# A change to a kernel

A Trainium2 kernel in raw Bass. Each change is traced through the code before it is run; then its result is given, and at the end why.

## The inputs

From the reference program:

~~~python
D_MODEL = 1024
BATCH = 1
SEQ = 512
DEPTH = 4
DEC_BATCH = 8
DEC_SEQ = 1
PAST_LEN = 512
PAGE_SIZE = 128
N_MIXERS = 3
N_RET_LAYERS = (DEPTH + 2) // 3
N_POOL_LAYERS = (DEPTH + 1) // 3
N_DSA_LAYERS = DEPTH // 3
RET_HEADS = 4
RET_KEY_DIM = D_MODEL // RET_HEADS
RET_VAL_DIM = 2 * RET_KEY_DIM
RET_CHUNK = 128
RET_IN = 2 * RET_HEADS * RET_KEY_DIM + 2 * RET_HEADS * RET_VAL_DIM
POOL_WINDOWS = (2, 4, 8, 16)
POOL_GROUP_DIM = D_MODEL // len(POOL_WINDOWS)
POOL_HIST = max(POOL_WINDOWS) - 1
ATTN_HEADS = 8
ATTN_HEAD_DIM = D_MODEL // ATTN_HEADS
IDX_HEADS = 4
IDX_DIM = 64
IDX_SCALE = (IDX_HEADS ** -0.5) * (IDX_DIM ** -0.5)
TOPK_MAX = 256
DSA_Q_BLOCK = 16
DSA_IN = 3 * D_MODEL + IDX_HEADS * IDX_DIM + IDX_DIM + IDX_HEADS
FFN_DIM = -(-8 * D_MODEL // (3 * 256)) * 256
ROPE_THETA = 10000.0
LN_EPS = 1e-5
DEEPNORM_ALPHA = (2.0 * DEPTH) ** 0.25
DEEPNORM_BETA = (8.0 * DEPTH) ** -0.25
kernel_name = "hybrid_retention_pool_dsa_decoder_step"
def setup_inputs(seed: int = 0) -> dict:
    key = jax.random.key(seed)
    ks = jax.random.split(key, 24)
    n_pages = PAST_LEN // PAGE_SIZE
    n_used = DEC_BATCH * n_pages
    n_phys = n_used + (n_used + 3) // 4
    def nrm(k, shape, scale):
        return jax.random.normal(k, shape, F32) * scale
    hv = RET_HEADS * RET_VAL_DIM
    return {
        "x_prompt": nrm(ks[0], (BATCH, SEQ, D_MODEL), 1.0),
        "x_sample": nrm(ks[1], (DEC_BATCH, DEC_SEQ, D_MODEL), 1.0),
        "state_ret": nrm(ks[2], (N_RET_LAYERS, DEC_BATCH, RET_HEADS, RET_KEY_DIM, RET_VAL_DIM), 0.5),
        "state_pool": nrm(ks[3], (N_POOL_LAYERS, DEC_BATCH, POOL_HIST, D_MODEL), 1.0),
        "cache_k": nrm(ks[4], (N_DSA_LAYERS, n_phys, PAGE_SIZE, ATTN_HEADS, ATTN_HEAD_DIM), 1.0),
        "cache_v": nrm(ks[5], (N_DSA_LAYERS, n_phys, PAGE_SIZE, ATTN_HEADS, ATTN_HEAD_DIM), 1.0),
        "cache_kidx": nrm(ks[6], (N_DSA_LAYERS, n_phys, PAGE_SIZE, IDX_DIM), 1.0),
        "page_table": jax.random.permutation(ks[7], n_phys)[:n_used].reshape(DEC_BATCH, n_pages).astype(jnp.int32),
        "ret_w_in": nrm(ks[8], (N_RET_LAYERS, D_MODEL, RET_IN), D_MODEL ** -0.5),
        "ret_norm_g": 1.0 + nrm(ks[9], (N_RET_LAYERS, hv), 0.02),
        "ret_w_out": nrm(ks[10], (N_RET_LAYERS, hv, D_MODEL), hv ** -0.5 * DEEPNORM_BETA),
        "pool_w_grp": nrm(ks[11], (N_POOL_LAYERS, len(POOL_WINDOWS), POOL_GROUP_DIM, POOL_GROUP_DIM),
                          POOL_GROUP_DIM ** -0.5 * DEEPNORM_BETA),
        "pool_scale": 1.0 + nrm(ks[12], (N_POOL_LAYERS, D_MODEL), 0.02),
        "dsa_w_in": nrm(ks[13], (N_DSA_LAYERS, D_MODEL, DSA_IN), D_MODEL ** -0.5),
        "dsa_w_out": nrm(ks[14], (N_DSA_LAYERS, D_MODEL, D_MODEL), D_MODEL ** -0.5 * DEEPNORM_BETA),
        "ffn_w_in": nrm(ks[15], (DEPTH, D_MODEL, 2 * FFN_DIM), D_MODEL ** -0.5),
        "ffn_w_out": nrm(ks[16], (DEPTH, FFN_DIM, D_MODEL), FFN_DIM ** -0.5 * DEEPNORM_BETA),
        "ln_g": 1.0 + nrm(ks[17], (DEPTH, 2, D_MODEL), 0.02),
        "ln_b": nrm(ks[18], (DEPTH, 2, D_MODEL), 0.02),
    }
def setup_inputs(seed=0):
    import zlib
    import numpy as np
    out = dict(_drawn_inputs(seed))
    spreads = {}
    factors = {'ret_norm_g': 8.0, 'pool_scale': 8.0}
    for name, (base, spread) in spreads.items():
        noise = np.random.default_rng([zlib.crc32(name.encode()), seed]).standard_normal(out[name].shape)
        drawn = base * np.exp(spread * noise) if base else spread * noise
        out[name] = __import__('jax').numpy.asarray(drawn.astype(out[name].dtype))
    for name, factor in factors.items():
        out[name] = (out[name] * factor).astype(out[name].dtype)
    return out
~~~

## The kernel

This version passes the check below. Parts that the changes do not touch are left out, as marked.

~~~python
from contextlib import ExitStack
import numpy as np
import concourse.bass as bass
from concourse import mybir
P = 128
D = 1024
DC = D // P
SEQ = 512
NB = 8
T = SEQ + NB
HALF = T // 2
QT = SEQ // P
# ... lines 13 to 19 left out
AH, AD = 8, 128
# ... lines 21 to 40 left out
for _l, _kind in enumerate(("ret", "pool", "dsa", "ret")):
# ... lines 42 to 50 left out
RET = dict(
# ... lines 52 to 57 left out
NORM = dict(stat=3, ln_v=4, ln_sd=1, ln_rs=1, ln_b=1, ln_d=8, ln_e=8, x_n=8, x_hi=8, x_lo=8)
STAT_AT = 300
WIDE = WINDOWS[-1]
NORM_POOL = dict(NORM, x_hi=2, x_lo=2)
HEAD_START = dict(z_add=8, h_lo=2, sil=1, h_raw=1, d_rope=3, o_lo=1, p_lo=1, pv=1, vv_tp=1)
PER = {
    "start": dict(x_tp=8, xs_tp=8, x_t=16, x_hi=8, x_lo=8, x_in=48, const=16 * 3, pages_in=16, tiny_c=2, carried=0, idr=1, **HEAD_START,
                  w_hi=0, w_lo=0, mm=0, w_in0=0, w_in1=0, w_in2=0, w_in3=0),
    "ret": RET,
    "up_a": dict(sil=2, h_raw=2, h_hi=2, h_lo=2), "up_b": dict(sil=2, h_raw=2, h_hi=2, h_lo=2),
    "down_a": dict(z_add=8), "down_b": dict(z_add=8, sq=8, sum_s=8, sum_q=8),
    "sums": dict(sq=8, sum_s=8, sum_q=8),
    "norm": NORM, "norm_pool": NORM_POOL,
    "pool": dict(pl_in=16 * 3, pl_tail=2, pl_hist=2, pl_out=16 * 3, tail_cp=2, w_id=2, w_mm=1, w_cp=1, win=41, d_hi=4, d_lo=4, y_sc=8,
# ... lines 72 to 78 stand in the diff
               vv_hi=2, vv_lo=2, kv_out=128, s_mm=8, s_sc=8, nmx=8, p_exp=8, p_rc=8, p_n=8, p_tp=8, p_hi=8, p_lo=8,
               pv=2, o_hi=2, o_lo=2),
    "past": dict(sp_pick=48, row=10, row_t=1, row_c=1, b64_mm=1, b64=2, qc=8, kmm=8, kr_v=8, pz=1, s64=1, pr=1,
                 sm=2, smx=2, sm_e=1, sm_n=2, pt_t=1, dg=1, pc=1, ov=1, om=1, oh=1, osum=2, o_hi=1, o_lo=1,
                 **{f"kp_in{b}": 32 for b in range(8)}),
    "proj": dict(z_add=8, sq=8, sum_s=8, sum_q=8, rtab_in=16),
    "end": dict(y_tp=8, ys_tp=2, y_cp=5, y_cv=5, y_out=64),
}
SHARED = dict(w_id="p_exp", w_mm="s_mm", w_cp="vv_hi", ki_w="qs", wcol="att", kx_t="att_m", kx_c="att_hi", kx_mm="att_lo", rel="gate_hi", lw="gate_lo",
              sc_mm="gate_m", sc_cp="kn_hi", b64_mm="sf_cp", b64="kt", qi_t="o_ag", qi_c="o_bn", qm="o_mm",
              prodi="o_n", pt_t="ot", om="qk_hi", oh="kn_lo", dg="qk_lo", ov="rope", osum="s_new", sm_e="sg_n", sm_n="sil_g",
              smx="raw_qk", sm="so_mm", pr="st_sc", s64="v_hi")
# ... lines 91 to 106 left out
RET_PLACE = {unit: n for n, unit in enumerate(RET_UNITS)}
class Marks:
    def __init__(self, nc, ctx):
# ... lines 110 to 113 left out
        count, unit = dict.fromkeys(names, 0), 0
        for stage, passes, units in STAGES:
            self.first[stage], self.unit0[stage] = dict(count), unit
# ... lines 117 to 124 left out
    def here(self, stage, i=0):
        per, first = self.per(stage), self.first[stage]
        def at(name, k):
            name = SHARED.get(name, name)
            return self.sem[name], i * per.get(name, 0) + (first[name] + k)
        return at
# ... lines 131 to 177 left out
def prompt_halves():
    return [slice(0, HALF), slice(HALF, T)]
# ... lines 180 to 184 left out
def trunk(nc, A, O):
    with ExitStack() as ctx:
        marks = Marks(nc, ctx)
        S = marks.sem
        V, C, G, M = nc.vector, nc.scalar, nc.gpsimd, nc.tensor
# ... lines 190 to 198 left out
        wf = sb("wf", [P, 11924])
        rtab = sb("rtab", [P, 2, T])
        ident = sb("ident", [P, P])
# ... lines 202 to 208 left out
        ps = ctx.enter_context(nc.psum_tensor("ps", [P, 8, 512], F32))
        def view(buf, start, a, b):
            return buf[:, start:start + a * b].rearrange("p (a b) -> p a b", a=a)
        h_h, h_l = view(rr, 0, FA, T), view(rr, FA * T, FA, T)
        sil, h_raw = view(wf, 4160, 2, T), view(wf, 5200, 2, T)
        sum_s, sum_q = (wf[:, n * T:(n + 1) * T] for n in range(2))
        sq, ln_e = view(wf, 2080, 2, T), view(wf, 2080, DC, T)
# ... lines 216 to 220 left out
        raw, q_f, k_f, sg = view(wf, 0, 4, T), view(wf, 2080, 2, T), view(wf, 3120, 2, T), view(wf, 4160, 4, T)
        mask = wf[:, 6240:6752]
        st = wf[:, 6752:10848].rearrange("p (r d e) -> p r d e", r=4, d=KC)
        sf = view(wf, 10900, KC, RV)
# ... lines 225 to 230 left out
            return [tiny[:, at + j * 4:at + j * 4 + 28:9] for j in range(2)]
        def hc(i, a, b):
            return headc[:, (i % 2) * 16 + a:(i % 2) * 16 + b]
        bn = tiny[:, 0:30].rearrange("p (t s) -> p t s", t=5)
        mv = tiny[:, 30:40].rearrange("p (t s) -> p t s", t=5)
        ve, rs, mhalf = tiny[:, 40:45], tiny[:, 45:50], tiny[:, 50:51]
        lve, lrs = tiny[:, 51:56], tiny[:, 56:61]
        hist, inv, tail = wf[:, 6240:7264], wf[:, 7264:7328], wf[:, 7328:8352]
        win = [view(wf, 8352, 2, SEQ), view(wf, 9376, 2, SEQ)]
        dd, ysc = view(wf, 10400, 2, T), view(wf, 4160, 2, T)
        d_h, d_l = view(rr, 0, DC, T), view(rr, DC * T, DC, T)
# ... lines 242 to 247 stand in the diff
        bias, sc = wf[:, 8320:9600], wf[:, 9600:10752]
        rotm, roti, causal = wf[:, 10752:10880], wf[:, 10880:11008], wf[:, 11008:11136]
        kvs = wf[:, 11136:11392].rearrange("p (w d) -> p w d", w=2)
        qs_d, ks_d, vs_d = (wf[:, 11392 + 64 * n:11456 + 64 * n].rearrange("p (h b) -> p h b", h=AH) for n in range(3))
        qi_h, qi_l = view(rr, 8320, 2, T), view(rr, 9360, 2, T)
        ki_h, ki_l = rr[:, 10400:10920], rr[:, 10920:11440]
        q_h, q_l = view(rr, 0, AH, T), view(rr, AH * T, AH, T)
        qa_h, qa_l, ka_h, ka_l = (rr[:, 8320 + n * T:8840 + n * T] for n in range(4))
        va_h, va_l = view(rr, 10400, QT, P), view(rr, 10912, QT, P)
        p_h, p_l = view(rr, 11424, 2, SEQ), view(rr, 12448, 2, SEQ)
        o_h, o_l = q_h, q_l
        kix_n, kix_s = view(wf, 3624, QT, ID), wf[0:NB, 3880:3944]
        qi_d, ki_d = view(wf, 11584, 2, NB), wf[:, 11600:11608]
# ... lines 261 to 263 left out
        kix = view(wf, 4160, NB * PAGES, ID)
        kiT = rtab[:].rearrange("p a t -> p (a t)")[:, 0:2 * SEQ].rearrange("p (a t) -> p a t", a=2)
        scs, rel = wf[0:NB, 7280:7793], wf[0:32, 7796:8309]
# ... lines 267 to 272 left out
        idx_u, row, part = (wf[0:NB, 4660 + P * n:4660 + P * (n + 1)] for n in range(3))
        far, far_new, rows = wf[0:NB, 5044:5172], wf[0:NB, 5172:5173], wf[:, 5174:5182]
        sp_, sm, pz = wf[:, 5184:5248], wf[0:64, 5250:5379], wf[:, 5380:5956]
        picked = [rtab[:].rearrange("p a t -> p (a t)")[:, 0:D]] + [
            wf[:, a:a + D] for a in (9600, 0, 1024, 2048, 3072, 6240, 8320)]
        om, pick_h, pick_b = wf[0:64, 0:D], wf[0:64, 11816:11824], wf[0:64, 11824:11832]
        prod, dg, osum = wf[:, 11608:11672], wf[0:64, 11672:11736], view(wf, 11736, NB, AH)
        smc = wf[0:64, 11880:11884]
        xin, xin_s = view(wf, 0, QT, D), wf[:, 4096:5120]
        yout, yout_s = view(wf, 6240, QT, D), wf[:, 0:1024]
        acc = [ps[:, 0:2, 0:HALF], ps[:, 2:4, 0:HALF]]
        def halves(ap):
            return ap.rearrange("p (h t) -> p h t", h=2)
# ... lines 286 to 349 left out
        def split_lo(dve, stage, i, k):
            n, m = slot_of(stage, i, k), columns(stage, i, k)
            dve.wait_ge(*unit_mark("w_hi", stage, i, k))
            V.tensor_tensor(whole(stage, k, w_l[:, n % 2, 0:m]), landed(stage, k, n, m),
                            whole(stage, k, w_h[:, n % 2, 0:m].bitcast(F32)),
                            ALU.subtract).then_inc(S["w_lo"], 1)
# ... lines 356 to 361 left out
        def multiply(pe, stage, i, k, rhs_h, rhs_l, cs, part=None):
# ... lines 363 to 368 left out
            for c in part:
                for lhs, rhs, term in ((wh, rhs_h, 0), (wh, rhs_l, 1), (wl, rhs_h, 2)):
                    for b, cols in enumerate(prompt_halves()):
                        mm = M.matmul(ps[:, 2 * (n % 2) + b, 0:HALF], lhs[:, c, :], rhs[:, c, cols],
# ... lines 373 to 375 left out
        def multiply_half(pe, stage, i, k, rhs_h, rhs_l, cs, b):
# ... lines 377 to 380 left out
            cols = prompt_halves()[b]
            for c in range(cs):
                mm = three(ps[:, 2 * (n % 2) + b, 0:HALF], wh[:, c, :], wl[:, c, :], rhs_h[:, c, cols], rhs_l[:, c, cols],
# ... lines 384 to 386 left out
        def multiply_first(pe, stage, rhs_h, rhs_l):
            at = marks.here(stage)
            pe.wait_ge(*unit_mark("w_lo", stage, 0, 1))
            def chunk(k, c, terms=(0, 1, 2)):
# ... lines 391 to 393 left out
                for term in terms:
                    lhs, rhs = ((wh, rhs_h), (wl, rhs_h), (wh, rhs_l))[term]
                    for b, cols in enumerate(prompt_halves()):
                        mm = M.matmul(ps[:, 2 * n + b, 0:HALF], lhs, rhs[:, c, cols],
# ... lines 398 to 412 left out
        def three(out, lhs_h, lhs_l, rhs_h, rhs_l, start=True, stop=True):
            M.matmul(out, lhs_h, rhs_h, start=start, stop=False)
            M.matmul(out, lhs_h, rhs_l, start=False, stop=False)
            return M.matmul(out, lhs_l, rhs_h, start=False, stop=stop)
# ... lines 417 to 424 left out
        def _(sp):
            sp.dma_start(xin, A["x_prompt"][0].rearrange("(t p) d -> p t d", p=P)).then_inc(S["x_in"], 16)
            sp.dma_start(ident[:], A["ident"]).then_inc(S["x_in"], 16)
# ... lines 428 to 456 left out
            for n, cols in ((2, slice(0, 512)), (3, slice(512, 768)), (4, slice(768, D))):
                sp.wait_ge(*at("y_cp", n if n < 4 else 5))
                sp.wait_ge(*at("y_cv", n))
                sp.dma_start(rows_out[:, :, cols], yout[:, :, cols]).then_inc(S["y_out"], 16)
# ... lines 461 to 467 left out
        def _(pool):
# ... lines 469 to 549 left out
            def load_tables(stage):
# ... lines 551 to 553 left out
                for dst, src in ((dtab, A["dsa_tab"].rearrange("a p t -> p a t")), (itab, A["idx_tab"].rearrange("a p t -> p a t")),
                                 (rotm, A["dsa_rot"]), (roti, A["idx_rot"]), (causal, A["causal"])):
                    pool.dma_start(dst, src).then_inc(S["tab_in"], 16)
                pool.dma_start(wf[0:64, 11816:11832], A["picks"]).then_inc(S["pk_in"], 16)
# ... lines 558 to 562 left out
            def kv_out(stage, n):
                past = marks.here("past" + stage[2:])
                for i in range(n):
                    at = marks.here(stage, i)
                    for q in range(2):
# ... lines 568 to 571 left out
                        for w, (name, src, few) in enumerate((("kn_cp", kn, 6), ("vn_cp", vn, 7))):
                            pool.wait_ge(*at(name, 2 * q + 2))
                            cols = bass.ds(i * (2 * AD) + q * AD, AD)
                            full = O[few][0, 0].rearrange("(t p) h d -> p t (h d)", p=P)[:, :, cols]
                            carry(pool)
                            pool.dma_start(full, src).then_inc(S["kv_out"], 16)
                            new = O[few + 3][0, :, 0].rearrange("b h d -> b (h d)")[:, cols]
# ... lines 579 to 627 left out
        def _(act):
# ... lines 629 to 631 left out
            def start(stage):
                at = marks.here(stage)
                act.wait_ge(*at("x_in", 48))
                C.activation(ident_r[:], ident[:], ACT.Copy).then_inc(S["idr"], 1)
# ... lines 636 to 639 left out
            def ret(stage):
# ... lines 641 to 644 left out
                def before_gates(i):
# ... lines 646 to 651 left out
                    def raw_qk(n):
                        if i:
                            act.wait_ge(*marks.here(stage, i - 1)("ot", n + 1))
                        C.activation(halves(raw[:, n]), acc[slot_of(stage, i, n) % 2], ACT.Copy,
                                     scale=1.0 if n < 2 else RK ** -0.5).then_inc(S["raw_qk"], 1)
                    def raw_v(n):
                        act.wait_ge(*at("rope", 8 if n >= 2 else 4))
                        C.activation(halves(raw[:, n]), acc[slot_of(stage, i, 4 + n) % 2], ACT.Copy).then_inc(S["raw_v"], 1)
                    def silu_g(n):
                        C.activation(halves(sg[:, n]), acc[slot_of(stage, i, 8 + n) % 2], ACT.Silu).then_inc(S["sil_g"], 1)
# ... lines 662 to 683 left out
                    def gate_hi(i, t):
                        act.wait_ge(*marks.here(stage, i)("gate_m", t + 1))
                        cols = slice(t * P, (t + 1) * P) if t < QT else slice(SEQ, T)
                        C.activation(gate_h[:, :, cols], sg[:, :, cols], ACT.Copy).then_inc(S["gate_hi"], 1)
# ... lines 688 to 773 left out
            def pooling(stage):
                at = marks.here(stage)
                C.activation(w_now, ident[:], ACT.Copy, scale=1.0 / WIDE - 1.0).then_inc(S["w_id"], 1)
                C.activation(w_was, ident[:], ACT.Copy, scale=1.0 / WIDE).then_inc(S["w_id"], 1)
# ... lines 778 to 791 left out
                for g in range(4):
# ... lines 793 to 796 left out
                    for m in range(2):
                        if g:
                            act.wait_ge(*at("z_add", 2 * g - 1 + m))
                        C.activation(halves(ysc[:, m]), acc[m], ACT.Copy, scale=headc[:, 2 * g + m:2 * g + m + 1]
# ... lines 801 to 804 left out
            def d_copy(at, k, stage, i, unit, slot):
                act.wait_ge(*unit_mark("mm", stage, i, unit))
                C.activation(halves(d_raw[:, slot]), acc[unit % 2], ACT.Copy).then_inc(S["d_raw"], 1)
            def index(stage):
                at = marks.here(stage)
                for k in range(4):
                    if k >= 2:
                        act.wait_ge(*at("d_rope", 3 * (k - 2) + 3))
                    d_copy(at, k, stage, 0, k, k % 2)
                    split_next(split_hi, act, stage, 0, k)
                    if k < 3:
                        act.wait_ge(*at("d_rope", 3 * k + 3))
                        C.activation(qi_h[:, k, :] if k < 2 else ki_h, d_f[:, k % 2], ACT.Copy).then_inc(S["d_hi"], 1)
# ... lines 818 to 828 left out
            def queries(stage):
                at = marks.here(stage)
                def point(n):
# ... lines 832 to 838 left out
                        act.wait_ge(*at("ki_w", 1))
                        C.activation(wcol, ps[0:32, 6, 301:302], ACT.Copy, scale=float(D)).then_inc(S["wcol"], 1)
                        C.activation(rel[:, PAST:PAST + 1], ps[0:32, 6, 300:301], ACT.Relu, scale=float(D)
                                     ).then_inc(S["rel"], 1)
                    elif 4 <= n < 4 + NB:
                        b = n - 4
                        act.wait_ge(*at("kx_t", b + 1))
                        C.activation(kiT[0:ID, b % 2], ps[0:ID, 7, :], ACT.Copy).then_inc(S["kx_c"], 1)
                    elif n == 13:
                        act.wait_ge(*at("kx_mm", NB))
                        C.activation(rel[:, 0:PAST], ps[0:32, 6, :], ACT.Relu).then_inc(S["rel"], 1)
                    elif n == 15:
# ... lines 851 to 864 stand in the diff
                    act.wait_ge(*at("d_rope", 3 * q))
                    d_copy(at, 0, stage, g // 2, 2 * q, 0)
                    split_next(split_hi, act, stage, g // 2, 2 * q)
                def query(g):
                    at, q = marks.here(stage, g // 2), g % 2
                    act.wait_ge(*at("s_mm", 4 * q))
                    C.activation(qa_h.rearrange("p (o t) -> p o t", o=1), q_h[:, g:g + 1, :], ACT.Copy).then_inc(S["qa_h"], 1)
                key_row(0)
                query(0)
                for g in range(2 * n):
                    i, q = g // 2, g % 2
                    at = marks.here(stage, i)
                    act.wait_ge(*at("d_rope", 3 * q + 3))
                    act.wait_ge(*at("s_mm", 4 * q))
                    C.activation(ka_h, d_f[:, 0], ACT.Copy).then_inc(S["k_hi"], 1)
# ... lines 880 to 890 left out
                    for t in range(QT):
                        w, m = (t + 1) * P, 4 * q + t
                        act.wait_ge(*at("nmx", m + 1))
                        C.activation(pe_[:, t % 2, 0:w], pe_[:, t % 2, 0:w], ACT.Exp, bias=dnm[:, t:t + 1],
# ... lines 895 to 904 left out
            def past(stage):
# ... lines 906 to 910 left out
                C.activation(sm, sm, ACT.Exp, bias=smc[:, 1:2], scale=ASCALE, accum_out=smc[:, 2:3]).then_inc(S["sm_e"], 1)
# ... lines 912 to 917 left out
            def up(stage, n):
                for i in passes(act, n):
                    at = marks.here(stage, i)
                    for q in range(2):
                        act.wait_ge(*unit_mark("mm", stage, i, 2 * q))
                        C.activation(halves(sil[:, q]), acc[0], ACT.Silu).then_inc(S["sil"], 1)
# ... lines 924 to 939 left out
            def last_norm(stage, which):
# ... lines 941 to 945 left out
                for c in range(DC):
                    act.wait_ge(*at("ln_e", c + 1))
                    col = which * DC + c
                    C.activation(x[:, c, :], ln_e[:, c], ACT.Identity, scale=lncol[:, 0, col:col + 1],
                                 bias=lncol[:, 1, col:col + 1]).then_inc(S["x_n"], 1)
# ... lines 951 to 955 left out
            def norm(stage, which):
# ... lines 957 to 959 left out
                for c in range(DC):
                    act.wait_ge(*at("ln_e", c + 1))
                    col = which * DC + c
                    def affine(to):
                        return C.activation(to[:, c, :], ln_e[:, c], ACT.Identity, scale=lncol[:, 0, col:col + 1],
                                            bias=lncol[:, 1, col:col + 1])
# ... lines 966 to 999 left out
        def _(dve):
            def x_lo(at, c, normed=False, skipped=0):
# ... lines 1002 to 1004 left out
                V.tensor_tensor(x_l[:, c, :], x[:, c, :], x_h[:, c, :].bitcast(F32), ALU.subtract
# ... lines 1006 to 1030 left out
            def ret(stage):
# ... lines 1032 to 1034 left out
                def before_gates(i):
                    at = marks.here(stage, i)
                    def rope(n):
# ... lines 1038 to 1041 left out
                        cos = rtab[:, 0:1, :].to_broadcast([P, 2, T])
                        sin = rtab[:, 1:2, :].to_broadcast([P, 2, T])
# ... lines 1044 to 1047 left out
                        V.tensor_tensor(f[:, 0], f[:, 0], two[:, 1], ALU.subtract).then_inc(S["rope"], 1)
                        V.tensor_tensor(f[:, 1], f[:, 1], two[:, 0], ALU.add).then_inc(S["rope"], 1)
                    def qk_lo(n):
                        dve.wait_ge(*at("qk_hi", n + 1))
                        V.tensor_tensor(qk_l[:, 2 * n:2 * n + 2], (q_f, k_f)[n],
                                        qk_h[:, 2 * n:2 * n + 2].bitcast(F32), ALU.subtract).then_inc(S["qk_lo"], 1)
                    def kn_lo(t):
                        dve.wait_ge(*at("kn_hi", t // 2 * 2 + 2))
                        V.scalar_tensor_tensor(kn_l[:, t], ps[:, 4 + t // 2, (t % 2) * RK:(t % 2 + 1) * RK],
                                               hc(i, t, t + 1), kn_h[:, t].bitcast(F32), ALU.mult, ALU.subtract
                                               ).then_inc(S["kn_lo"], 1)
                    def v_lo(n):
                        dve.wait_ge(*at("v_hi", n + 1))
                        if n < VC:
                            cols = slice(n * P, (n + 1) * P)
                            V.tensor_tensor(v_l[:, 0:QT, cols], view(ps[:, VT_BANK[n]], 0, QT, P),
                                            v_h[:, 0:QT, cols].bitcast(F32), ALU.subtract).then_inc(S["v_lo"], 1)
                        else:
                            V.tensor_tensor(v_l[0:NB, QT, :], ps[0:NB, VT_BANK[n], :],
                                            v_h[0:NB, QT, :].bitcast(F32), ALU.subtract).then_inc(S["v_lo"], 1)
# ... lines 1068 to 1074 left out
                    def att_lo(t):
                        dve.wait_ge(*at("att_hi", t + 1))
                        n = SEQ - t * P
                        V.tensor_tensor(att_l[:, ATT_AT[t]:ATT_AT[t] + n], am[:, t % 2, 0:n],
                                        att_h[:, ATT_AT[t]:ATT_AT[t] + n].bitcast(F32), ALU.subtract
# ... lines 1080 to 1094 left out
                    def centre(i, t):
# ... lines 1096 to 1099 left out
                        V.tensor_scalar(normed(t)[0:n], ps[0:n, O_BANK[t], :], mv[0:n, t, 0:1],
                                        rs[0:n, t:t + 1], ALU.subtract, ALU.mult).then_inc(S["o_n"], 1)
                    def gate(i, t):
# ... lines 1103 to 1105 left out
                        cols, n = (slice(t * P, (t + 1) * P), P) if t < QT else (slice(SEQ, T), NB)
                        V.tensor_tensor(sg[:, :, cols], view(ps[:, OT_BANK[t]], 0, VC, n), sg[:, :, cols], ALU.mult
                                        ).then_inc(S["gate_m"], 1)
                    def gate_lo(i, t):
                        dve.wait_ge(*marks.here(stage, i)("gate_hi", t + 1))
                        cols = slice(t * P, (t + 1) * P) if t < QT else slice(SEQ, T)
                        V.tensor_tensor(gate_l[:, :, cols], sg[:, :, cols], gate_h[:, :, cols].bitcast(F32),
                                        ALU.subtract).then_inc(S["gate_lo"], 1)
# ... lines 1114 to 1222 left out
                def project(i):
                    last = i == RH - 1
                    for k in range(12, 20):
                        dve.wait_ge(*unit_mark("mm", stage, i, k))
                        V.tensor_tensor(halves(x[:, k - 12]), acc[slot_of(stage, i, k) % 2], halves(x[:, k - 12]), ALU.add
# ... lines 1228 to 1236 left out
            def pooling(stage):
# ... lines 1238 to 1256 left out
                for g, w in enumerate(WINDOWS):
                    xs = x[:, 2 * g:2 * g + 2, 0:SEQ]
                    xd = x[:, 2 * g:2 * g + 2, SEQ:T]
                    table = inv[:, 16 * g:16 * g + 16].rearrange("p (o t) -> p o t", o=1).to_broadcast([P, 2, 16])
                    if w == WIDE:
# ... lines 1262 to 1265 left out
                        win_op(n, lambda: V.scalar_tensor_tensor(dd[:, :, 1:16:2], xs[:, :, 0:1].to_broadcast([P, 2, 8]),
# ... lines 1267 to 1270 left out
                    else:
# ... lines 1272 to 1281 left out
                        win_op(n, lambda: V.scalar_tensor_tensor(dd[:, :, 16:SEQ], last[:, :, 16:SEQ], 1.0 / w,
                                                                 xs[:, :, 16:SEQ], ALU.mult, ALU.subtract))
# ... lines 1284 to 1289 left out
                    win_op(n, lambda: V.tensor_tensor(dd[:, :, 0:16], dd[:, :, 0:16], xs[:, :, 0:16], ALU.subtract))
                    win_op(0, lambda: V.tensor_tensor(dd[:, :, SEQ:T], dd[:, :, SEQ:T], xd, ALU.add))
                    n = done[0]
                    win_op(n, lambda: V.scalar_tensor_tensor(dd[:, :, SEQ:T], dd[:, :, SEQ:T], 1.0 / w, xd, ALU.mult,
                                                             ALU.subtract))
                    assert done[0] == POOL_OPS[g], done
                    dve.wait_ge(*at("d_hi", g + 1))
                    V.tensor_tensor(d_l[:, 2 * g:2 * g + 2], dd, d_h[:, 2 * g:2 * g + 2].bitcast(F32), ALU.subtract
# ... lines 1298 to 1302 left out
            def d_rotate(at, k, tab, slot, to, bank=4):
                dve.wait_ge(*at("rot", k + 1))
                dve.wait_ge(*at("d_rope", 3 * k))
                V.tensor_tensor(halves(d_t), ps[:, bank:bank + 2, 0:HALF], halves(tab[:, 1]), ALU.mult).then_inc(S["d_rope"], 1)
                V.tensor_tensor(d_f[:, to], d_raw[:, slot], tab[:, 0], ALU.mult).then_inc(S["d_rope"], 1)
                dve.wait_ge(*at("d_rope", 3 * k + 2))
                V.tensor_tensor(d_f[:, to], d_f[:, to], d_t, ALU.add).then_inc(S["d_rope"], 1)
            def index(stage):
                at = marks.here(stage)
                dve.wait_ge(*at("tab_in", 80))
                for k in range(4):
                    split_next(split_lo, dve, stage, 0, k)
                    if k < 3:
                        d_rotate(at, k, itab, k % 2, k % 2)
                        dve.wait_ge(*at("d_rope", 3 * k + 3))
                        keep = qi_d[:, k] if k < 2 else ki_d
                        V.tensor_copy(keep, d_f[:, k % 2, SEQ:T]).then_inc(S["sv_i"], 1)
                        dve.wait_ge(*at("d_hi", k + 1))
                        hi, lo = (qi_h[:, k, :], qi_l[:, k, :]) if k < 2 else (ki_h, ki_l)
                        V.tensor_tensor(lo, d_f[:, k % 2], hi.bitcast(F32), ALU.subtract).then_inc(S["d_lo"], 1)
# ... lines 1323 to 1338 left out
            def queries(stage):
                at = marks.here(stage)
                def pick(r):
                    t, ev = r // 16 + 1, 2 * r
                    s_t = sc[:, SC_AT[t]:SC_AT[t] + (t + 1) * P]
                    dve.wait_ge(*(at("pick", ev) if ev else at("sc", 0)))
                    V.max(mx8, s_t).then_inc(S["pick"], 1)
                    dve.wait_ge(*at("pick", ev + 1))
                    V.match_replace(s_t, mx8, s_t, GONE).then_inc(S["pick"], 1)
                def point(n):
                    if n == 0:
# ... lines 1350 to 1352 left out
                        for h in range(IH):
                            V.tensor_scalar(wd[0:NB, h], ident[0:NB, 0:NB], wi_s[0:NB, h:h + 1], None, ALU.mult
# ... lines 1355 to 1358 left out
                        dve.wait_ge(*at("base", 2))
                        V.tensor_tensor(base[:, 1:4], base_f[:, 1:4], base_f[:, 0:3], ALU.subtract).then_inc(S["base"], 1)
                        dve.wait_ge(*at("base", 3))
                        V.tensor_scalar(base[:, 1:4], base[:, 1:4], -1.0, float(P), ALU.add, ALU.mult).then_inc(S["base"], 1)
                    elif n == 2:
                        dve.wait_ge(*at("qm", 1))
                        dve.wait_ge(*at("qi_c", 2))
                        for b in range(NB):
                            V.tensor_copy(qm[0:ID, b, :, b:b + 1], qiT[0:ID, :, b:b + 1]).then_inc(S["qm"], 1)
                        new = ki_d[0:ID].rearrange("p (o b) -> p o b", o=1).to_broadcast([ID, IH, NB])
                        V.tensor_tensor(prodi[0:ID], qiT[0:ID], new, ALU.mult).then_inc(S["prodi"], 1)
# ... lines 1370 to 1385 stand in the diff
                    w = (t + 1) * P
                    V.tensor_scalar(bias[:, BIAS_AT[t]:BIAS_AT[t] + w], sc[:, SC_AT[t]:SC_AT[t] + w], 0.5 * GONE, -BIG,
                                    ALU.is_gt, ALU.mult).then_inc(S["bias"], 1)
                dve.wait_ge(*at("bias", 4))
            def attend(stage, n):
                dve.wait_ge(*marks.here(stage)("kv_out", 0))
                late = marks.here("past" + stage[2:])
                dve.wait_ge(*late("sc_cp", 0))
                def select(op):
                    r = op // 3
                    if op % 3 == 0:
                        if r:
# ... lines 1398 to 1419 left out
                def key_row(g):
# ... lines 1421 to 1423 left out
                    d_rotate(at, q, dtab, 0, 0, 5)
                def query(g):
# ... lines 1426 to 1428 left out
                    V.tensor_copy(qa_l.rearrange("p (o t) -> p o t", o=1), q_l[:, g:g + 1, :].bitcast(F32)
# ... lines 1430 to 1433 left out
                for g in range(2 * n):
                    i, q = g // 2, g % 2
                    at = marks.here(stage, i)
                    dve.wait_ge(*at("d_rope", 3 * q + 3))
                    V.tensor_copy(ks_d[:, g:g + 1], d_f[:, 0:1, SEQ:T]).then_inc(S["ks_cp"], 1)
                    dve.wait_ge(*at("k_hi", q + 1))
                    V.tensor_tensor(ka_l, d_f[:, 0], ka_h.bitcast(F32), ALU.subtract).then_inc(S["k_lo"], 1)
                    split_next(split_lo, dve, stage, i, 2 * q + 1)
                    dve.wait_ge(*at("d_raw", 2 * q + 2))
                    V.tensor_copy(vs_d[:, g:g + 1], d_raw[:, 1:2, SEQ:T]).then_inc(S["ks_cp"], 1)
                    dve.wait_ge(*at("vn_cp", 2 * q + 2))
                    V.tensor_tensor(va_l, view(ps[:, 7], 0, QT, P), va_h.bitcast(F32), ALU.subtract
# ... lines 1446 to 1450 left out
                    for t in range(QT):
# ... lines 1452 to 1456 left out
                        V.tensor_tensor_reduce(out=pe_[:, t % 2, 0:w], in0=ps[:, 4 + t, 0:w], in1=bias[:, to:to + w],
# ... lines 1458 to 1478 left out
                    V.tensor_tensor(o_l[:, g:g + 1, 0:SEQ], ps[:, 4:5, :], o_h[:, g:g + 1, 0:SEQ].bitcast(F32), ALU.subtract
                                    ).then_inc(S["o_lo"], 1)
            def past(stage):
                at = marks.here(stage)
                V.tensor_tensor(prod.rearrange("p (b h) -> p b h", b=NB), qs_d.rearrange("p h b -> p b h"),
# ... lines 1484 to 1507 left out
                V.tensor_scalar(dg, ident[0:64, 0:64], sm[:, TOPK:TOPK + 1], None, ALU.mult).then_inc(S["dg"], 1)
# ... lines 1509 to 1525 left out
                V.tensor_tensor(o_l[:, :, SEQ:T], osum.rearrange("p b h -> p h b"), o_h[:, :, SEQ:T].bitcast(F32),
                                ALU.subtract).then_inc(S["o_lo"], 1)
            def p_lo(at, m, t):
                w = (t + 1) * P
                dve.wait_ge(*at("p_hi", m + 1))
                V.tensor_tensor(p_l[:, t % 2, 0:w], ps[:, 4 + t, 0:w], p_h[:, t % 2, 0:w].bitcast(F32), ALU.subtract
                                ).then_inc(S["p_lo"], 1)
            def up(stage, n):
                for i in passes(dve, n):
                    at = marks.here(stage, i)
                    for q in range(2):
# ... lines 1537 to 1540 left out
                        V.tensor_tensor(halves(h_raw[:, q]), acc[1], halves(sil[:, q]), ALU.mult).then_inc(S["h_raw"], 1)
# ... lines 1542 to 1544 left out
                        V.tensor_tensor(h_l[:, at_m, :], h_raw[:, q:q + 1], h_h[:, at_m, :].bitcast(F32),
                                        ALU.subtract).then_inc(S["h_lo"], 1)
            def down(stage, kind):
                at = marks.here(stage)
                for k in range(8):
                    dve.wait_ge(*unit_mark("mm", stage, 0, k))
                    if kind == "down_b":
                        V.tensor_tensor(halves(x[:, k]), acc[k % 2], halves(x[:, k]), ALU.add).then_inc(S["z_add"], 1)
                    else:
                        V.scalar_tensor_tensor(halves(x[:, k]), halves(x[:, k]), ALPHA, acc[k % 2], ALU.mult, ALU.add
# ... lines 1555 to 1560 left out
            def norm(stage):
                at = marks.here(stage)
                mean, square = (ps[:, 6 + n, STAT_AT:STAT_AT + QT + 1] for n in range(2))
                def less_mean(c):
                    V.tensor_tensor(halves(ln_e[:, c]), halves(x[:, c]), ps[:, 4:6, 0:HALF], ALU.subtract
# ... lines 1566 to 1576 left out
                V.tensor_tensor(lve, square, lve, ALU.subtract).then_inc(S["ln_v"], 1)
# ... lines 1578 to 1589 left out
                if stage == f"norm{DEPTH - 1}b":
# ... lines 1591 to 1593 left out
                    for c in range(DC):
                        dve.wait_ge(*at("ln_d", c + 1))
                        V.tensor_tensor(halves(ln_e[:, c]), halves(ln_e[:, c]), ps[:, 6:8, 0:HALF], ALU.mult
# ... lines 1597 to 1606 left out
                for c in range(DC):
                    dve.wait_ge(*at("ln_d", c + 1))
                    V.tensor_tensor(halves(ln_e[:, c]), halves(ln_e[:, c]), ps[:, 6:8, 0:HALF], ALU.mult
# ... lines 1610 to 1639 left out
        def _(pe):
            def turn(out, src, n):
                return M.transpose(out, src, ident[0:n, 0:n])
# ... lines 1643 to 1652 left out
            def ret(stage):
# ... lines 1654 to 1680 left out
                for i in range(RH):
# ... lines 1682 to 1718 left out
                    def turn_outputs(i, t, free):
# ... lines 1720 to 1723 left out
                        for c in range(VC):
                            if t < QT:
                                mm = turn(ps[:, OT_BANK[t], c * P:(c + 1) * P], normed(t)[:, c * P:(c + 1) * P], P)
                            else:
                                rows = ident[0:36, 0:64].rearrange("p (j g) -> p g j", j=2)[:, 0:NB // 2]
                                mm = M.matmul(ps[:, OT_BANK[t], c * NB:(c + 1) * NB], normed(t)[0:36, c * P:(c + 1) * P],
# ... lines 1730 to 1738 left out
                    def spread_v(i, b):
# ... lines 1740 to 1745 left out
                        one = ident_r[0:NB, b:b + 1].to_broadcast([NB, P])
                        M.matmul(ps[:, spread_bank(i, b), :], one, v_h[0:NB, QT, :], start=True, stop=False)
                        M.matmul(ps[:, spread_bank(i, b), :], one, v_l[0:NB, QT, :], start=False, stop=True).then_inc(S["vb"], 1)
                    def read_states(i, g):
# ... lines 1750 to 1752 left out
                        for d in range(KC):
                            for j in range(2):
                                mm = M.matmul(ps[32 * j:32 * j + 4, 6, :], qz[:, i % 2, d, g, j, :],
# ... lines 1756 to 1835 left out
            def pooling(stage):
# ... lines 1837 to 1850 left out
                def wide_window(m, shifts):
# ... lines 1852 to 1854 left out
                    for j in shifts:
                        first = j + j % 2
                        for part in (x_h, x_l):
                            mm = M.matmul(ps[:, 4 + m, first:SEQ], w_was if j else w_now, part[:, c, first - j:SEQ - j],
# ... lines 1859 to 1868 left out
                for g in range(4):
# ... lines 1870 to 1874 left out
                    for m in range(2):
                        for b, cols in enumerate(prompt_halves()):
                            for c in range(2):
                                to = slice(m * P, (m + 1) * P)
                                mm = three(ps[:, 2 * m + b, 0:HALF], wh[:, c, to], wl[:, c, to],
                                           d_h[:, 2 * g + c, cols], d_l[:, 2 * g + c, cols], c == 0, c == 1)
                    mm.then_inc(S["mm"], 1)
            def rotate(at, k, m, slot, bank=4):
                for b, cols in enumerate(prompt_halves()):
                    mm = M.matmul(ps[:, bank + b, 0:HALF], m, d_raw[:, slot, cols], start=True, stop=True)
                mm.then_inc(S["rot"], 1)
            def index(stage):
# ... lines 1887 to 1890 left out
                for k in range(4):
                    if k >= 2:
                        pe.wait_ge(*at("d_raw", k - 1))
                        multiply(pe, stage, 0, k, x_h, x_l, DC)
                    if k < 3:
                        pe.wait_ge(*at("d_raw", k + 1))
                        if k:
                            pe.wait_ge(*at("d_rope", 3 * k))
                        rotate(at, k, roti, k % 2)
                pe.wait_ge(*at("d_rope", 9))
                pe.wait_ge(*at("d_raw", 4))
                for t in range(QT):
                    turn(ps[:, 6, t * P:(t + 1) * P], d_raw[:, 1, t * P:(t + 1) * P], P)
                    turn(ps[:, 7, P + t * ID:P + (t + 1) * ID], d_f[0:ID, 0, t * P:(t + 1) * P], ID)
                turn(ps[0:NB, 7, 0:P], d_raw[:, 1, SEQ:T], P)
                turn(ps[0:NB, 7, 384:448], d_f[0:ID, 0, SEQ:T], ID).then_inc(S["wi_tp"], 1)
# ... lines 1907 to 1914 left out
            def queries(stage):
                at = marks.here(stage)
                def point(n):
# ... lines 1918 to 1927 left out
                    elif n == 3:
                        pe.wait_ge(*at("prodi", 1))
                        pe.wait_ge(*at("qm", 13))
                        M.matmul(ps[0:32, 6, 300:301], prodi[0:ID].rearrange("p h b -> p (h b)"), avg[0:ID, 0:1],
                                 start=True, stop=True)
                        M.matmul(ps[0:32, 6, 301:302], wd[0:NB].rearrange("p h b -> p (h b)"), avg[0:NB, 0:1],
                                 start=True, stop=True).then_inc(S["ki_w"], 1)
                    if 5 <= n < 5 + NB:
# ... lines 1936 to 1939 left out
                        M.matmul(ps[0:32, 6, :], qm[0:ID, b].rearrange("p h b -> p (h b)"), kiT[0:ID, b % 2],
                                 start=(b == 0), stop=(b == NB - 1)).then_inc(S["kx_mm"], 1)
                    if 4 <= n < 4 + NB:
                        b = n - 4
                        if b == 0:
                            pe.wait_ge(*at("kx_in", 0))
                        for j in range(PAGES):
                            mm = turn(ps[0:ID, 7, j * P:(j + 1) * P], kix[:, b * PAGES + j, :], P)
                        mm.then_inc(S["kx_t"], 1)
                    elif n == 15:
                        pe.wait_ge(*at("rel", 2))
                        pe.wait_ge(*at("lw", 1))
# ... lines 1952 to 1966 stand in the diff
                for k, part in pieces:
                    multiply(pe, stage, 0, k, x_h, x_l, DC, part)
                late = marks.here("past" + stage[2:])
                def key_row(g):
                    at, q = marks.here(stage, g // 2), g % 2
# ... lines 1972 to 1977 stand in the diff
                    at = marks.here(stage, i)
                    multiply(pe, stage, i, 2 * q + 1, x_h, x_l, DC, range(4, 8))
                    pe.wait_ge(*at("d_rope", 3 * q + 3))
                    for t in range(QT):
                        turn(ps[:, 6, t * P:(t + 1) * P], d_f[:, 0, t * P:(t + 1) * P], P)
                    pe.wait_ge(*at("o_lo", q))
                    turn(ps[0:NB, 4, 0:P], d_f[:, 0, SEQ:T], P).then_inc(S["kk_tp"], 1)
                    pe.wait_ge(*at("d_raw", 2 * q + 2))
                    pe.wait_ge(*at("p_lo", 4 * q))
                    for t in range(QT):
                        turn(ps[:, 7, t * P:(t + 1) * P], d_raw[:, 1, t * P:(t + 1) * P], P)
                    turn(ps[0:NB, 5, 0:P], d_raw[:, 1, SEQ:T], P).then_inc(S["vv_tp"], 1)
# ... lines 1990 to 2027 left out
            def past(stage):
                at = marks.here(stage)
                def spread_q(b):
                    if b >= 2:
                        pe.wait_ge(*at("kmm", b - 1))
                    for h in range(AH):
                        mm = M.matmul(ps[:, 2 * (b % 2) + h // 4, (h % 4) * AD:(h % 4 + 1) * AD],
                                      qs_d[:, h, b:b + 1].to_broadcast([P, P]), ident[:], start=True, stop=True)
# ... lines 2036 to 2039 left out
                M.matmul(ps[0:64, 4, 0:TOPK], expand, far, start=True, stop=True)
                pe.wait_ge(*at("pr", 1))
                M.matmul(ps[0:64, 7, 0:1], prod, avg[:, 0:1], start=True, stop=True)
                M.matmul(ps[0:64, 7, 303:304], expand, far_new, start=True, stop=True).then_inc(S["b64_mm"], 1)
# ... lines 2044 to 2049 left out
                M.matmul(ps[:, 7, 64:128], avg[0:64, :], dg, start=True, stop=True).then_inc(S["pt_t"], 1)
                pe.wait_ge(*at("pc", 1))
                pe.wait_ge(*at("b64", 2))
                for b in range(NB):
                    pe.wait_ge(*at(f"kp_in{b}", 32))
                    for a in range(2):
                        mm = M.matmul(ps[0:64, 4 + a, :], pz[:, b * 64:(b + 1) * 64], picked[b][:, a * SEQ:(a + 1) * SEQ],
# ... lines 2057 to 2059 left out
                for h in range(AH):
                    mm = M.matmul(ps[:, 6, h * NB:(h + 1) * NB], om[:, h * AD:(h + 1) * AD], pick_b, start=True, stop=True)
                mm.then_inc(S["oh"], 1)
            def project(stage):
                at = marks.here(stage)
                pe.wait_ge(*at("o_lo", 0))
                for k in range(8):
                    pe.wait_ge(*(at("d_raw", 0) if k < 2 else at("z_add", k - 1)))
# ... lines 2068 to 2087 left out
            def hold(n):
                for _ in range(n):
                    M.matmul(ps[:, 0, 0:2 * P], ident_r[:], ident_r[:].unsqueeze(1).broadcast_to([P, 2, P]),
                             start=True, stop=True)
            def norm(stage, before):
# ... lines 2093 to 2098 left out
                for b, cols in enumerate(prompt_halves()):
                    mm = M.matmul(ps[:, 4 + b, 0:HALF], avg[:], sum_s[:, cols], start=True, stop=True)
                mm.then_inc(S["stat"], 1)
                for n, (total, name) in enumerate(((sum_s, "sum_s"), (sum_q, "sum_q"))):
                    pe.wait_ge(*at(name, 0))
                    for t in range(QT + 1):
                        first = t * P if t < QT else T - P
                        mm = M.matmul(ps[:, 6 + n, STAT_AT + t:STAT_AT + t + 1], total[:, first:first + P], avg[:, 0:1],
# ... lines 2107 to 2111 left out
                for b, cols in enumerate(prompt_halves()):
                    for t in range(QT + 1):
                        a, e = max(t * P, cols.start), min(t * P + P, cols.stop)
                        if a < e:
                            first = t * P if t < QT else T - P
                            mm = M.matmul(ps[:, 6 + b, a - cols.start:e - cols.start], lrs[:, t:t + 1].to_broadcast([P, P]),
                                          ident[:, a - first:e - first], start=True, stop=True)
# ... lines 2119 to 2166 left out
def constants():
# ... lines 2168 to 2188 left out
    return {"dsa_tab": table(AD // 2, P), "idx_tab": table(ID // 2, P), "dsa_rot": exchange(AD), "idx_rot": exchange(ID),
# ... lines 2190 to 2192 left out
            "ident": np.eye(P, dtype=f), "ret_tab": table(P, P), "decay": decay, "head_col": col}
# ... lines 2194 to 2199 left out
def kernel(**inputs):
# ... lines 2201 to 2207 left out
    outs = [nc.dram_tensor(f"out_{i}", shape, F32, kind="ExternalOutput").ap() for i, shape in enumerate(_OUTS)]
# ... lines 2209 to 2211 left out
~~~

## The check

Each version is built for the chip and then run in the instruction-level simulator with its race detector on. The run must end, and the outputs must be finite and agree with the reference within bounds. A version can fail by a data race, a semaphore race, a deadlock, NaN or inf, wrong values, a read of memory that it has not written, or a refusal by the build. The simulator fills memory that was never written with NaN and refuses most reads of bytes that still belong to an earlier tile.

## Change 1, to the kernel above

~~~diff
--- before.py
+++ after.py
@@ -72,7 +72,7 @@
                  z_add=8, sq=8, sum_s=8, sum_q=8),
     "idx": dict(tab_in=16 * 5, kv_out=32, d_raw=4, rot=3, d_rope=9, d_hi=3, d_lo=3, wi_tp=1,
                 ki_cp=4, s_idx=12, rl=12, sc=15, sv_i=3, kx_in=16 * 32, pt_in=16 * 3, pk_in=16),
-    "q": dict(pick=96, bias=4, d_raw=8, rot=8, d_rope=24, q_hi=8, q_lo=8, qs_cp=8,
+    "q": dict(pick=96, bias=4, d_raw=8, rot=8, d_rope=8, q_hi=8, q_lo=8, qs_cp=8,
               qi_t=2, qi_c=2, qm=13, prodi=1, ki_w=1, wcol=1, kx_t=8, kx_c=8, kx_mm=8, rel=2,
               lw=1, sc_mm=1, sc_cp=2, base=4),
     "kv": dict(d_raw=4, rot=2, d_rope=6, qa_h=2, qa_l=2, k_hi=2, k_lo=2, ks_cp=4, kk_tp=2, vv_tp=2, kn_cp=4, vn_cp=4,
@@ -242,6 +242,7 @@
         w_now, w_was = (rr[:, 2 * DC * T + n * P:2 * DC * T + (n + 1) * P] for n in range(2))
         d_raw, d_f, d_t = view(wf, 0, 2, T), view(wf, 1040, 2, T), wf[:, 2080:2600]
         rl = view(wf, 2600, 2, SEQ)
+        turned = [view(wf, 1040 + n * 2 * T, 2, T) for n in range(2)]
         kn, vn = view(wf, 2600, QT, P), view(wf, 3112, QT, P)
         pe_ = view(wf, 3624, 2, SEQ)
         dtab, itab = view(wf, 6240, 2, T), view(wf, 7280, 2, T)
@@ -851,14 +852,18 @@
                         act.wait_ge(*at("sc_mm", 1))
                         C.activation(scs[:, 0:PAST], ps[0:NB, 7, :], ACT.Copy).then_inc(S["sc_cp"], 1)
                         C.activation(scs[:, PAST:PAST + 1], ps[0:NB, 6, 0:1], ACT.Copy).then_inc(S["sc_cp"], 1)
+                def query_hi(k):
+                    act.wait_ge(*at("rot", k + 1))
+                    C.activation(halves(q_h[:, k, :]), ps[:, 4:6, 0:HALF], ACT.Copy).then_inc(S["q_hi"], 1)
                 for k in range(8):
-                    act.wait_ge(*at("d_rope", 3 * (k - 2) + 3))
+                    act.wait_ge(*at("d_rope", max(k - 1, 0)))
                     d_copy(at, k, stage, 0, k, k % 2)
                     split_next(split_hi, act, stage, 0, k)
                     point(2 * k)
-                    act.wait_ge(*at("d_rope", 3 * k + 3))
-                    C.activation(q_h[:, k, :], d_f[:, k % 2], ACT.Copy).then_inc(S["q_hi"], 1)
+                    if k:
+                        query_hi(k - 1)
                     point(2 * k + 1)
+                query_hi(7)
             def attend(stage, n):
                 def key_row(g):
                     at, q = marks.here(stage, g // 2), g % 2
@@ -1370,16 +1375,25 @@
                     elif n == 4:
                         dve.wait_ge(*at("wcol", 1))
                         V.tensor_scalar(lw, fold, wcol, None, ALU.mult).then_inc(S["lw"], 1)
+                def query_lo(k):
+                    dve.wait_ge(*at("q_hi", k + 1))
+                    V.tensor_copy(qs_d[:, k], ps[:, 5, HALF - NB:HALF]).then_inc(S["qs_cp"], 1)
+                    V.tensor_tensor(halves(q_l[:, k]), ps[:, 4:6, 0:HALF], halves(q_h[:, k].bitcast(F32)), ALU.subtract
+                                    ).then_inc(S["q_lo"], 1)
                 for k in range(8):
                     split_next(split_lo, dve, stage, 0, k)
                     point(2 * k)
-                    d_rotate(at, k, dtab, k % 2, k % 2)
-                    dve.wait_ge(*at("d_rope", 3 * k + 3))
-                    V.tensor_copy(qs_d[:, k], d_f[:, k % 2, SEQ:T]).then_inc(S["qs_cp"], 1)
-                    dve.wait_ge(*at("q_hi", k + 1))
-                    V.tensor_tensor(q_l[:, k], d_f[:, k % 2], q_h[:, k].bitcast(F32), ALU.subtract).then_inc(S["q_lo"], 1)
-                    for r in range(6):
+                    dve.wait_ge(*at("d_raw", k + 1))
+                    dve.wait_ge(*at("rot", k - 1))
+                    V.tensor_tensor(turned[k % 2], d_raw[:, k % 2:k % 2 + 1, :].to_broadcast([P, 2, T]), dtab, ALU.mult
+                                    ).then_inc(S["d_rope"], 1)
+                    for r in range(3):
                         pick(6 * k + r)
+                    if k:
+                        query_lo(k - 1)
+                    for r in range(3, 6):
+                        pick(6 * k + r)
+                query_lo(7)
                 V.tensor_copy(bias[:, 0:P], causal).then_inc(S["bias"], 1)
                 dve.wait_ge(*at("pick", 96))
                 for t in range(1, QT):
@@ -1952,15 +1966,22 @@
                         M.matmul(ps[0:NB, 7, :], lw, rel[:, 0:PAST], start=True, stop=True)
                         M.matmul(ps[0:NB, 6, 0:1], lw, rel[:, PAST:PAST + 1], start=True, stop=True
                                  ).then_inc(S["sc_mm"], 1)
+                def turn_query(k):
+                    pe.wait_ge(*at("d_rope", k + 1))
+                    pe.wait_ge(*at("q_lo", k))
+                    for b, cols in enumerate(prompt_halves()):
+                        M.matmul(ps[:, 4 + b, 0:HALF], ident[:], turned[k % 2][:, 0, cols], start=True, stop=False)
+                        mm = M.matmul(ps[:, 4 + b, 0:HALF], rotm, turned[k % 2][:, 1, cols], start=False, stop=True)
+                    mm.then_inc(S["rot"], 1)
                 pe.wait_ge(*at("rl", 0))
                 for k in range(8):
                     pe.wait_ge(*at("d_raw", k - 1))
                     multiply(pe, stage, 0, k, x_h, x_l, DC)
                     point(2 * k)
-                    pe.wait_ge(*at("d_raw", k + 1))
-                    pe.wait_ge(*at("d_rope", 3 * k))
-                    rotate(at, k, rotm, k % 2)
+                    if k:
+                        turn_query(k - 1)
                     point(2 * k + 1)
+                turn_query(7)
             def attend(stage, n):
                 pieces = [(0, range(0, 4)), (0, range(4, 8)), (1, range(0, 2)), (1, range(2, 4))]
                 pe.wait_ge(*marks.here(stage)("d_raw", 0))
@@ -1972,6 +1993,7 @@
                     pe.wait_ge(*at("d_raw", 2 * q + 1))
                     rotate(at, q, rotm, 0, 5)
                 pe.wait_ge(*late("sc_cp", 0))
+                pe.wait_ge(*marks.here(stage)("q_lo", 0))
                 key_row(0)
                 for g in range(2 * n):
                     i, q = g // 2, g % 2
~~~

### Trace

1. Hunks in order.
- PER["q"]: `d_rope` goes from 24 to 8.
- A new view `turned[n]` covers wf columns 1040..2080 (n=0) and 2080..3120 (n=1).
- ACT `queries`: `query_hi(k)` reads PSUM banks 4,5 into `q_h`, one trip late. The d_copy wait becomes `d_rope, max(k-1,0)`.
- DVE `queries`: one multiply into `turned[k%2]`, a wait on `rot, k-1`, and `query_lo` reading banks 4,5. The six picks are split 3+3.
- PE `queries`: `turn_query(k)` makes four matmuls into banks 4,5, using `ident` and `rotm`.
- PE `attend`: one extra wait on `q_lo`.

2. Counts. DVE increments d_rope once in each of 8 trips, so 8 matches the table. rot is 8 (turn_query 0..7), q_hi 8, q_lo 8, qs_cp 8, d_raw 8. Picks are 6k..6k+5, 48 in all at two increments each, which gives 96. In kv, `at("d_rope", 0)` now means all eight of q. A left-out line might still wait for an old q d_rope value; the printed lines hold none.

3. What did `turned` replace? Columns 1040..2080 were `d_f` and 2080..2600 `d_t`. Columns 2600..3120 are the head of `rl` (2600..3624).
- Trip 0 writes turned[0]. The last outside reader of d_f is the PE transpose group ending in `wi_tp`. DVE first waits `d_raw, 1`, which ACT gives after `mm` of unit 0 in q. PE issues that multiply after the transposes, and the TensorE page of the Trainium skill says matmuls complete in program order. The ACT reads of d_f for `d_hi` precede that d_copy on ACT.
- Trip 1 writes turned[1]. Is rl still being read? Trip 0's `pick(0)` waits `at("sc", 0)`, which is every sc of the index stage, on this same queue. The sc lines are not printed, but that wait covers their completion.
- Above it, `kix_n` starts at 3624 and `kix` at 4160, both clear of 3120. Some views (qm, wd, qiT, prodi) have their places in left-out lines, so overlap with 2600..3120 cannot be ruled out from print.

4. Reuse of turned. Trip k=2 writes turned[0], last read by turn_query(0), which raises rot to 1. The wait is `at("rot", k - 1)` = 1. At k=7 the wait is rot 6, given by turn_query(5), the last reader of slot 1. At k=0 the value is one below the stage start and already met. These fit exactly.

5. Reuse of d_raw. ACT d_copy(k) overwrites slot k%2, which DVE's trip k-2 read, raising d_rope to k-1. The wait is k-1. At k=0 and 1 it is the index total, and the mm wait covers the wi_tp transposes of slot 1. PE no longer reads d_raw in this stage, so no second reader needs protection.

6. PSUM banks 4,5. turn_query(k) waits `d_rope, k+1` and `q_lo, k`. q_lo reaches k after query_lo(k-1).
- query_lo first copies bank 5 with its own increment, then subtracts from banks 4,5. VectorE's queue is strict FIFO, and q_lo sits on the second instruction.
- Its wait `q_hi, k+1` places both DVE reads after ACT's read of the same banks, so ACT and DVE do not collide.
- ACT's next query_hi waits rot, which waits q_lo.
- For k=0 the earlier readers are d_t in index (covered by d_rope) and the relu stage (`at("rl", 0)`).
- multiply stays in banks 0..3 and the points in 6,7. Each bank's group opens with start=True and closes before the next is touched; banks 4 and 5 are separate zero regions.

7. Arithmetic. Before: raw·cos + (rotm·raw)·sin. Now: ident·(raw·cos) + rotm·(raw·sin). These agree only if sin is equal on a row and its partner.
- Does the table hold the sign? Its body is left out, but `table(P, P)` from the same function serves ret, whose code does subtract for one half and add for the other, so it takes an unsigned sine. With `table(AD // 2, P)` the sign then belongs in `exchange(AD)`. The two halves share frequencies, so the factor commutes.
- Columns: T−NB..T lie in the second half at 252..260, and `ps[:, 5, HALF - NB:HALF]` is exactly that. The cos part is turned[:,0] and the sine part turned[:,1], matching dtab[0] and dtab[1].

8. Operands. in0 is `[P,1,T]` broadcast to `[P,2,T]`, and dtab and the output are `[P,2,T]`. Both matmul operands are F32, as in the old rotate. The query_lo subtraction has one PSUM input and one SBUF input. `dtab` landed before DVE passed `tab_in, 80`; `rotm` reaches PE through that DVE wait and later d_rope increments.

9. Progress, trip 1.
- PE: multiply(1), point(2), turn_query(0) (needs d_rope 1, from DVE trip 0), point(3).
- ACT: d_copy(1), split_hi, point(2), query_hi(0) (rot 1), point(3), which waits `ki_w` from PE point(3).
- DVE: split_lo, point(2) (qi_c), turned[1] (d_raw 2, rot 0), picks, then query_lo(0) (q_hi 1).
PE point(3) needs prodi and qm from DVE point(2), which precedes query_lo. No cycle.

10. Progress, middle trip 4. PE turn_query(3) needs d_rope 4 and q_lo 3, both from DVE trip 3. DVE query_lo(3) needs q_hi 4, hence rot 4. PE point(9) needs the kx copy of ACT point(8), which comes before ACT's query_hi(3).

11. Progress, last trip. At trip 7 PE point(15) needs rel and lw, made earlier, and ACT point(15) then waits sc_mm. After the loops, turn_query(7) needs d_rope 8 and q_lo 7, query_hi(7) needs rot 8, and query_lo(7) needs q_hi 8. The chain is linear.

12. Hand-over to attend.
- PE key_row(0) rotates into banks 5,6. Bank 5 is still read by query_lo(7), and the added `q_lo, 0` wait closes that; `sc_cp, 0` closes bank 6.
- Bank 4 is written later on PE.
- ACT's d_copy into slot 0 waits d_rope 0, all eight multiplies. DVE's d_t and d_f writes wait the kv rot 1, after turn_query(7) on PE.
- kn and vn overlap turned[1], but kk_tp and vv_tp, which PE gives later still, come between.
- ACT query(0) reads q_h[:,0] written by ACT. The d_rope total it awaited follows DVE's wait on q_hi 7, so that write is complete. DVE query(0) on q_l is behind DVE's own wait on `bias` 4, whose increments follow query_lo(7).

13. Weighing. No printed access is left open. The riskiest new access is turned[1] over the rl columns, closed by `at("sc", 0)` in pick(0), together with bank 5 at the hand-over, closed by the new q_lo wait. The remaining doubt is unseen view placements and the table's sign. The forecast is a pass.

Verdict before the run: it passes the check (chance of passing: 82 in 100).

### Result

The version passed the check. It also gave the right result on a Trainium2 chip.

## Why change 1 passed

A near version failed with a data race:

~~~text
PsumBankConflict: PSUM bank conflict (core 0): PE WRITE(ps) and the earlier DVE READ(ps) both use PSUM bank 5, partitions 0-31, and nothing orders them: the earlier instruction is DVE instruction #1094 and engine PE is only synchronized with DVE instructions through #1086.
Prior Instruction I-7679 : DVE TensorTensor out=[dt.float32r@rr_set+7800:[[13984, 128], [1, 520]]] in=[dt.float32@ps_set+2048:[[4096, 128], [512, 2], [1, 260]], dt.float32@rr_set+3640:[[13984, 128], [1, 520]]] op=AluOpType.subtract  update:S[q_lo]++1
[cut]
~~~

From that version to this one:

~~~diff
--- before.py
+++ after.py
@@ -1994,4 +1994,5 @@
                     rotate(at, q, rotm, 0, 5)
                 pe.wait_ge(*late("sc_cp", 0))
+                pe.wait_ge(*marks.here(stage)("q_lo", 0))
                 key_row(0)
                 for g in range(2 * n):
~~~

The place where this could most easily have broken is the hand-over to `attend`. `query_lo(7)` now runs after the loop and reads `ps[:, 4:6, 0:HALF]`. PE's `key_row(0)` calls `rotate(at, q, rotm, 0, 5)`, which starts in bank 5.

The near version differs only by lacking `pe.wait_ge(*marks.here(stage)("q_lo", 0))`. Its message names DVE's subtract with output at `rr_set+7800`. That is 4160 + 7·520, so `q_l[:, 7]`, with PSUM input at element 2048, banks 4 and 5. PE was synchronized only through #1086, and the read is #1094. The PE instruction is cut from the message and is likely the first matmul of `key_row(0)`.

In the kernel before the change, ACT waited `at("d_rope", 3 * k + 3)` (24 at k=7) before `point(15)` raised `sc_cp`, so PE's `late("sc_cp", 0)` carried DVE's last bank reads. Now `point(15)` precedes `query_hi(7)`, so `sc_cp` no longer covers `query_lo(7)`.

Inside the loop, `pe.wait_ge(*at("q_lo", k))` guards the same banks. `dve.wait_ge(*at("rot", k - 1))` guards `turned`.

The rule is in the message and the PSUM skill page: two engines on one bank and quadrant must be ordered.

The trace in hindsight. The forecast was right. Step 12 decided it: "Bank 5 is still read by query_lo(7), and the added `q_lo, 0` wait closes that"; the near run confirms it.

Step 12 also has a false step: "The d_rope total it awaited follows DVE's wait on q_hi 7". The eighth multiply is issued before `query_lo(6)`, so it follows only `query_lo(5)`'s wait on q_hi 6. That still covers `q_h[:, 0]`, which needs q_hi 1.

Step 7 inferred the table's sign and step 3 left unseen view placements open; both rested on left-out lines. The pass, in the simulator and on the chip, shows no fault from either.

To carry over. When a stage's last PSUM reads move behind its loop, check that the next stage's first write to those banks waits on a semaphore that is raised by those reads or still carries them. A wait inherited through another engine, such as `sc_cp` here, may now be raised before them.
